# A change to a kernel

A Trainium2 kernel in raw Bass. Each change is traced through the code before it is run; then its result is given, and at the end why.

## The inputs

From the reference program:

~~~python
D_MODEL = 2048
BATCH = 1
SEQ = 512
DEPTH = 2
GRID_W = 64
CTX_LEN = 256
D_MIX = D_MODEL
D_CONV = D_MIX // 4
D_ATTN = D_MIX // 2
D_POOL = D_MIX // 4
N_HEADS = 8
V_DIM = D_ATTN // N_HEADS
QK_DIM = V_DIM // 2
ATTN_SCALE = QK_DIM ** -0.5
Q_BLOCK = 128
CONV_W = 3
POOL_WINDOWS = (2, 4, 8, 16)
N_POOL_GROUPS = 4
POOL_GROUP = D_POOL // N_POOL_GROUPS
ROPE_THETA = 10000.0
LN_EPS = 1e-5
RMS_EPS = 1e-5
DEEPNORM_ALPHA = (2 * DEPTH) ** 0.25
DEEPNORM_BETA = (8 * DEPTH) ** -0.25
SPLIT_SIZES = (D_CONV, D_CONV, D_CONV, D_CONV, D_ATTN, D_ATTN, D_ATTN, D_ATTN, D_POOL, D_POOL)
SPLIT_POINTS = tuple(int(s) for s in np.cumsum(SPLIT_SIZES)[:-1])
D_IN = sum(SPLIT_SIZES)
ATT_K_OFF = 4 * D_CONV + D_ATTN
ATT_V_END = 4 * D_CONV + 3 * D_ATTN
DEPTH_2 = 1
D_MIX_2 = D_MODEL
HEAD_DIM = 64
D_ATTN_2 = D_MIX_2 // 2
D_CONV_2 = D_MIX_2 - D_ATTN_2
N_Q_HEADS = D_ATTN_2 // HEAD_DIM
N_KV_HEADS = 4
GQA_GROUP = N_Q_HEADS // N_KV_HEADS
D_KV = N_KV_HEADS * HEAD_DIM
def setup_inputs(seed=0):
    out = dict(first_inputs(seed))
    for name, value in second_inputs(seed + 1).items():
        if name != "x":
            out[name + "_2"] = value
    return out
def setup_inputs(seed=0):
    import zlib
    import numpy as np
    out = dict(_drawn_inputs(seed))
    spreads = {}
    factors = {'ctx': 4.619,
     'b_mod': 6.473,
     'lam_q1': 8.0,
     'lam_k1': 8.0,
     'lam_q2': 8.0,
     'lam_k2': 8.0,
     'subln_g': 52.34,
     'pool_scale': 58.128,
     'sinks_2': 21.111,
     'rel_bias_2': 3.016}
    for name, (base, spread) in spreads.items():
        noise = np.random.default_rng([zlib.crc32(name.encode()), seed]).standard_normal(out[name].shape)
        drawn = base * np.exp(spread * noise) if base else spread * noise
        out[name] = __import__('jax').numpy.asarray(drawn.astype(out[name].dtype))
    for name, factor in factors.items():
        out[name] = (out[name] * factor).astype(out[name].dtype)
    return out
~~~

## The kernel

This version passes the check below. Parts that the changes do not touch are left out, as marked.

~~~python
import math
from contextlib import ExitStack
import numpy as np
import concourse.bass as bass
from concourse import mybir
F32 = mybir.dt.float32
F32R = mybir.dt.float32r
BF16 = mybir.dt.bfloat16
ALU = mybir.AluOpType
ACT = mybir.ActivationFunctionType
AX_X = mybir.AxisListType.X
P = 128
D = 2048
KT = D // P
SEQ, CTX = 512, 256
# ... lines 16 to 18 left out
PAD = max(WINDOWS) // 2
# ... lines 20 to 49 left out
TILE0 = {}
_at = 0
for _n, _i, _t in STREAM:
    TILE0[_n] = _at
# ... lines 54 to 72 left out
class At:
    def __init__(self, c, k=0, i=0):
        if isinstance(i, int):
            c, k, i = c + k * i, 0, 0
        self.c, self.k, self.i = c, k, i
    def __add__(self, n):
        return At(self.c + n, self.k, self.i)
    def __sub__(self, n):
        return self + -n
    @property
    def odd(self):
        assert self.k % 2 == 0
        return self.c % 2
    @property
    def half(self):
        assert self.k % 2 == 0
        return At(self.c // 2, self.k // 2, self.i)
    def times(self, n):
        return At(self.c * n, self.k * n, self.i)
    @property
    def val(self):
        return self.i * self.k + self.c if self.k else self.c
def build(nc, A, out):
    with ExitStack() as ctx:
# ... lines 97 to 101 left out
        def sem(name, credit=0):
            s = ctx.enter_context(nc.semaphore(name))
            credits[id(s)] = credit
            return s
# ... lines 106 to 110 left out
        h_hi = sb("h_hi", KT * SEQ, F32R)
        h_lo = sb("h_lo", KT * SEQ, F32R)
        xy = sb("xy", KT * SEQ)
# ... lines 114 to 120 left out
        qb = sb("qb", SEQ)
# ... lines 122 to 127 left out
        t2 = sb("t2", SEQ)
# ... lines 129 to 141 left out
        S = psum("S", 2048)
        pv = psum("pv", 512)
# ... lines 144 to 150 left out
        mod0_sums, mod0_cols = misc, pv
        x_quarters = tuple(t.rearrange("p (k t) -> p k t", t=SEQ) for t in (gates[:, 0:4 * SEQ], c_ctx_row[:, 0:4 * SEQ]))
        whole = (evt, ev[3])
        whole_early = (evt, t2)
        c_rows = ((gates[:, 2048:2048 + D // 2], crow[:, :]),
                  (c_ctx_row[:, 0:D // 2], c_ctx_row[:, D // 2:D]),
                  (gates[:, 2048:2048 + D // 2], crow[:, :]))
        product = vtok[:, 768:1024].bitcast(BF16)
        xy3 = xy[:, :].rearrange("p (k t) -> p k t", t=SEQ)
        maps = [work[:, (SEQ + CTX) * m:(SEQ + CTX) * (m + 1)] for m in range(2)]
        a_t = work[:, 1536:1536 + 6 * SEQ]
# ... lines 162 to 168 stand in the diff
        POOL_FIRST, DVE_LAST = 11, 12
        last_dev = (pv[:, 0:SEQ // 2], misc[:, 0:SEQ // 2])
        POOLW = 2096
        s2 = [work[:, 1024 * e:1024 * (e + 1)] for e in range(2)]
        k2 = work[:, 2048:3072]
# ... lines 174 to 224 left out
        hhi_done = sem("hhi_done")
        hlo_done = sem("hlo_done", 2)
# ... lines 227 to 252 left out
        r_done = sem("r_done", 4)
        mean_done = sem("mean_done")
        d_ready = sem("d_ready")
        sq_ready = sem("sq_ready")
        sq_used = sem("sq_used", 4)
        sq_added = sem("sq_added", 1)
# ... lines 259 to 264 stand in the diff
        b_used = sem("b_used", 1)
        s2_ready = sem("s2_ready")
        m2_ready = sem("m2_ready")
        e2_done = sem("e2_done")
        p2_ready = sem("p2_ready")
        t2_done = sem("t2_done")
# ... lines 271 to 283 left out
        rest_done = sem("rest_done", 2)
# ... lines 285 to 291 left out
        def shown(s, n):
            n = (n if isinstance(n, At) else At(n)) + credits[id(s)]
            assert n.c > 0 or n.k, "a wait for nothing"
            return n.val
# ... lines 296 to 298 left out
        def vec(name, c=0, n=1):
            a = VEC_AT[name]
            return vecs[:, bass.ds(c + a, n)]
# ... lines 302 to 314 left out
        def early_x(k):
            return tile(xy, k, SEQ)
        def tile(t, k, T):
            return t[:, bass.ds(k * SEQ, T)]
        UPPER = KT * CTX
        H_FROM = {"c.h": 0, "c.y": UPPER, "kv1": UPPER}
        def inputs(c, t, k):
            T = CTX if c in H_FROM else SEQ
            return t[:, bass.ds(k * T + H_FROM.get(c, 0), T)]
# ... lines 324 to 328 left out
        def u_padded(is_x):
            T = SEQ if is_x else CTX
            L = T + 2 * PAD
            return xy[:, U_AT[is_x]:U_AT[is_x] + 4 * L].rearrange("p (g l) -> p g l", l=L)
        early_boxes = (work[:, 2608:2608 + 528], work[:, 2608 + 528:2608 + 2 * 528])
        early_d = work[:, 3664:3664 + SEQ]
        early_mix = S[:, SEQ:2 * SEQ]
        def part(c, k, T=SEQ):
            return xy[:, bass.ds(k * CTX + KT * CTX, CTX)] if c == "c" else tile(xy, k, T)
        def norm_buffers(c):
            if c == "c":
                return kb[:, 0:CTX], qb[:, 0:CTX], pv, [vtok[:, CTX * n:CTX * (n + 1)] for n in range(4)]
            return t2, t1, misc, [ev[0]] + [work[:, 3072 + SEQ * n:3072 + SEQ * (n + 1)] for n in range(3)]
        def loop(eng, first, last, body):
            with eng.Fori(first, last) as i:
                body(i)
# ... lines 345 to 347 left out
        H_AT = {"c.h": 0, "c.y": 16, "a.h": 32, "a.y": 48, "kv1": 64, "b.h": 80, "b.y": 96, "g.h": 112,
# ... lines 349 to 351 left out
        LN_AT = {"c": 0, "a": 16, "b": 32, "cln": 48, "g": 56}
# ... lines 353 to 372 left out
        def _(sp):
# ... lines 374 to 395 left out
            for e in range(M0_STEPS):
# ... lines 397 to 407 left out
                sp.dma_start(xy[:, s * D:(s + 1) * D], A["wm0"][e:e + 1]).then_inc(m0_landed[s], 16)
# ... lines 409 to 440 left out
        def _(pool):
# ... lines 442 to 496 left out
            def residual(c, phase, x):
                T = TOK.get(c, SEQ)
                def body(i, begun=False, last=False):
                    for p in range(4):
# ... lines 501 to 510 left out
                        pool.dma_start((qb, kb)[p % 2][:, 0:T],
# ... lines 512 to 526 left out
            def store(c, dst, count):
                pool.wait_ge(x_ready, shown(x_ready, count))
                pool.dma_start(dst, xy3 if c != "c" else xy[:, KT * CTX:].rearrange("p (k t) -> p k t", t=CTX))\
                    .then_inc(x_st, 16)
            grant(pool, rest_done)
# ... lines 532 to 549 left out
            pool.wait_ge(hlo_done, shown(hlo_done, H_AT["c.h"] + KT))
# ... lines 551 to 588 left out
            pool.wait_ge(x_st, shown(x_st, 32))
            pool.wait_ge(dve_phase, shown(dve_phase, after("bconv")))
            c_row(2)
            head_step("b")
            pool.wait_ge(dve_phase, shown(dve_phase, after("bhead")))
            pool_weights(1)
# ... lines 595 to 603 stand in the diff
            pool.wait_ge(dve_phase, shown(dve_phase, after("kv2")))
            def biases(i):
                pool.wait_ge(b_used, shown(b_used, At(0, 1, i)))
                pool.sem_inc(pool_step, 1)
                for e in range(2):
                    rows = bass.AP(bias_d.tensor, i * (2 * P * 384) + (e * P * 384 + BLOCK - 1), [[383, P], [1, 256]])
# ... lines 610 to 615 left out
            for h in range(2):
                pool.wait_ge(last_rest_ready, shown(last_rest_ready, h + 1))
                for k in range(8, KT):
                    x = tile(xy, k, SEQ)[:, TOKENS[h]]
                    nc.gpsimd.tensor_tensor(x, x, t1[:, TOKENS[h]], ALU.subtract).then_inc(last_rest_done, 1)
                if h == 0:
                    for k in range(POOL_FIRST, KT):
                        x = tile(xy, k, SEQ)[:, TOKENS[0]]
                        pool.wait_ge(n_ready, shown(n_ready, LN_AT["g"] + k + 1))
                        nc.gpsimd.tensor_scalar(x, x, vec("ln_g2", k), vec("ln_b2", k), ALU.mult, ALU.add)\
                            .then_inc(pool_out, 1)
        @block.scalar
        def _(act):
            def f(out, in_, func=ACT.Copy, **kw):
                return nc.scalar.activation(out, in_, func, **kw)
# ... lines 631 to 645 left out
            def modulate_pair(c, src, T, scale, bias, i, normed=None, to=whole):
                for s in range(2):
                    k = i * 2 + s
                    if normed is not None:
                        act.wait_ge(n_ready, shown(n_ready, At(normed + s + 1, 2, i)))
                    if s == 0 or normed is not None:
                        act.wait_ge(hlo_done, shown(hlo_done, At(H_AT[c] + s - 1, 2, i)))
                        f(to[s][:, 0:T], src(k), ACT.Identity, scale=scale(k), bias=bias(k))
                    f(inputs(c, h_hi, k), src(k), ACT.Identity, scale=scale(k), bias=bias(k)).then_inc(hhi_done, 1)
            def modulate(c, src, T, scale, bias, first=0, last=KT, normed=None, to=whole):
                loop(act, first // 2, last // 2, lambda i: modulate_pair(c, src, T, scale, bias, i, normed, to))
            def split_y(c, T, first=0, last=KT):
                def body(i):
                    for s in range(4):
                        f(tile(h_hi, i * 4 + s, T), part(c, i * 4 + s, T)).then_inc(hhi_done, 1)
                loop(act, first // 4, last // 4, body)
            def half_and_tanh(x, half, th):
                f(half, x, ACT.Copy, scale=0.5)
                return f(th, x, ACT.Tanh, scale=0.5)
# ... lines 665 to 693 left out
            def heads(c):
# ... lines 695 to 697 left out
                def inverse_root(i):
# ... lines 699 to 702 left out
                    f(t2[:, 0:T], misc[:, 0:T], ACT.Ln, scale=1.0 / P, bias=eps[:, 0:1]).then_inc(var_ready, 1)
                    act.drain()
                    f(t2[:, 0:T], t2[:, 0:T], ACT.Exp, scale=-0.5).then_inc(sd_done, 1)
                def exps(i, p):
# ... lines 707 to 709 left out
                    for m in range(2):
                        e = f(maps[m][:, 0:NK], S[:, 1024 * m:1024 * m + NK], ACT.Exp,
                              bias=small[:, m:m + 1], accum_out=small[:, 2 + m:3 + m])
                    e.then_inc(exp_done, 1)
                def projected(i, p):
# ... lines 715 to 723 left out
                    if p == 0:
                        f(ev[0][:, 0:T], x, scale=QK ** -0.5).then_inc(acc_free, 1)
# ... lines 726 to 729 left out
                def attention_evac(i, p):
# ... lines 731 to 733 left out
                    f(a_t[:, 0:NK // P * T].rearrange("p (k t) -> p k t", t=T)[:, :, P * p:P * (p + 1)],
                      S[:, 0:NK].rearrange("p (k q) -> p k q", q=P)).then_inc(at_evac, 1)
# ... lines 736 to 738 left out
                def squared(i, osq):
                    act.wait_ge(pv_done, shown(pv_done, At(h0, 1, i)))
                    f(osq[:, 0:T], pv[:, 0:T], ACT.Square).then_inc(osq_done, 1)
# ... lines 742 to 845 left out
            def y_high(c, n):
                k = FIRST_OUT[c][n]
                T = TOK[c]
                f(inputs("c.y", h_hi, k) if c == "c" else tile(h_hi, k, T), part(c, k, T)).then_inc(hhi_done, 1)
# ... lines 850 to 877 left out
            def in_place(p):
                for n in range(4 * p, 4 * p + 4):
                    f(ctx_tile(n), ctx_tile(n), ACT.Identity, scale=mod(3, 1, n), bias=mod(3, 0, n))
            def kv1_high(k):
                f(inputs("kv1", h_hi, k), ctx_tile(k)).then_inc(hhi_done, 1)
            def project_out(c, phase, which):
                T = TOK.get(c, SEQ)
                def body(i, split=True):
                    for p in range(4):
# ... lines 887 to 891 left out
                        f(ev[p][:, 0:T], acc[a.odd][:, 0:T], scale=mod(which, 2, i * 4 + p)).then_inc(acc_free, 1)
                        for n in early_pairs(c, i, p):
                            act.wait_ge(early_x_land, shown(early_x_land, 8 * KT))
                            modulate_pair("a.h", early_x, SEQ, *by_set(0), n, to=whole_early)
# ... lines 896 to 934 left out
            def inverse_deviation(c, to=t2):
                act.wait_ge(dev_ready, shown(dev_ready, ST_NO[c] + 1))
                f(t2[:], t2[:], ACT.Ln, bias=eps[:, 0:1])
                act.drain()
                f(to[:], t2[:], ACT.Exp, scale=-0.5).then_inc(ln_sd, 1)
            def squares_to_add(c, T, g, base=0):
                to = norm_buffers(c)[3]
                act.wait_ge(sq_added, shown(sq_added, At(D_AT[c], 4, g)))
                for n in range(4):
                    act.wait_ge(d_ready, shown(d_ready, At(D_AT[c] + n + 1, 4, g)))
                    f(to[n][:, 0:T], part(c, base + g * 4 + n, T), ACT.Square).then_inc(sq_ready, 1)
            def deviation(c, T, count):
                _, var, bank, _ = norm_buffers(c)
                log_and_exp()
                act.wait_ge(sq_used, shown(sq_used, SQ_AT[c] + 1))
                f(var[:, 0:T], bank[:, 0:T], ACT.Ln, scale=1.0 / (count * P), bias=eps[:, 0:1])
                act.drain()
# ... lines 952 to 958 stand in the diff
            grant(act, acc_free, exp_done, at_evac, var_ready, vt_evac, t2_evac)
            act.wait_ge(vecs_land, shown(vecs_land, 16))
            f(t1[:, 0:48], vec("c0", 0, 48), ACT.Tanh, scale=0.5).then_inc(setup_act, 1)
            act.wait_ge(setup_dve, shown(setup_dve, 2))
            f(small[:, 4:8], small[:, 0:4], ACT.Exp).then_inc(setup_act, 1)
# ... lines 964 to 968 left out
            def early_high(q):
# ... lines 970 to 974 left out
                for n in range(4):
                    k = 4 * q + n
                    f(h_hi[:, x_place(n)], x_quarters[q % 2][:, n, :], scale=mod(0, 1, k)).then_inc(e_hi, 1)
                    f(h_hi[:, ctx_place(n)], ctx_tile(k), scale=mod(1, 1, k)).then_inc(e_hi, 1)
# ... lines 979 to 1012 left out
            for g in range(4):
                f(u_padded(True)[:, g, PAD:PAD + SEQ], S[:, SEQ * g:SEQ * (g + 1)]).then_inc(u_evac, 1)
            for c, layer, l in (("c", 0, 0), ("a", 0, 0), ("b", 2, 1)):
                T = TOK[c]
                which = {"c": 1, "a": 0, "b": 2}[c]
                if c == "a":
                    act.wait_ge(x_land, shown(x_land, 8 * KT))
                    hi(At(TILE0["aconv"] + 1))
                    act.wait_ge(tile_done, shown(tile_done, TILE0["aconv"]))
                    act.wait_ge(r_done, shown(r_done, 16))
                    modulate("a.h", late_x, SEQ, *by_set(0), KT // 2, KT)
                if c == "b":
                    hi(At(TILE0["bconv"] + 1))
                    act.wait_ge(tile_done, shown(tile_done, TILE0["bconv"]))
                    modulate("b.h", early_x, SEQ, *by_set(2), KT // 2, KT)
                conv(c)
                heads(c)
                if c == "b":
                    pooling(c)
                    act.wait_ge(tile_done, shown(tile_done, TILE0[c + "out"]))
# ... lines 1033 to 1036 left out
                if c == "a":
                    hi(At(TILE0["kv1"] + 1), (1,))
# ... lines 1039 to 1064 left out
                    for i in range(5, 7):
                        kv1(i, early=True)
                    kv1(7)
                if c == "b":
                    hi(At(TILE0["glu"] + 1), (1,))
                    log_and_exp()
# ... lines 1071 to 1079 stand in the diff
                f(t2[:], work[:, 1:1 + SEQ], scale=vec("dw", c * TAPS + 1)).then_inc(taps_begun, 1)
            def glu(i, first=False):
                if not first:
                    act.wait_ge(x_st, shown(x_st, 64))
                for p in range(6):
                    ch, q = p // 3, p % 3
                    j, a = j_at("glu", i, p), a_at("glu", i, p)
# ... lines 1087 to 1091 left out
                    elif q < 2:
                        act.wait_ge(conv_done, shown(conv_done, At(CONV0["glu"] + ch, 2, i)))
# ... lines 1094 to 1097 left out
                    if q == 0:
                        f(ev[0][:], x, scale=0.5).then_inc(acc_free, 1)
                    elif q == 1:
                        f(evt[:], x, ACT.Tanh, scale=0.5).then_inc(acc_free, 1)
# ... lines 1102 to 1105 left out
            glu(0, first=True)
            loop(act, 1, 4, glu)
# ... lines 1108 to 1122 left out
            def conv_silu(i):
                us = [tile(xy, i * 2 + (6 + s), SEQ) for s in range(2)]
                for s in range(2):
                    act.wait_ge(n_ready, shown(n_ready, At(LN_AT["cln"] + s - 1, 2, i)))
                    act.wait_ge(u2_ready, shown(u2_ready, At(s - 3, 2, i)))
                    f(us[s], us[s], ACT.Identity, scale=vec("cln_g", i * 2 + (s - 2)), bias=vec("cln_b", i * 2 + (s - 2)))
# ... lines 1129 to 1136 left out
            def pw_input(k):
                act.wait_ge(half_done, shown(half_done, j_at("attn2", 7, 1) + 1))
                f(tile(h_hi, 8 + k, SEQ), tile(xy, 8 + k, SEQ)).then_inc(hhi_done, 1)
            def attn2(i, proj=True, attn=True, silu=False, gate=True):
                for p in range(2):
# ... lines 1142 to 1144 left out
                    if not attn and p == 0:
                        value_columns(1)
                        act.wait_ge(conv_done, shown(conv_done, CONV0["glu"] + 8))
# ... lines 1148 to 1151 left out
                    if attn and p == 0:
                        for e in range(2):
                            act.wait_ge(m2_ready, shown(m2_ready, At(e - 1, 2, i)))
                            o = 8 + 12 * e
                            for b in range(4):
                                s = s2[e][:, 256 * b + (P if b == 0 else 0):256 * (b + 1)]
                                f(s, s, ACT.Exp, bias=small[:, o + b:o + b + 1],
                                  accum_out=small[:, o + 4 + b:o + 5 + b])
                            f(small[:, o + 8:o + 12], small[:, o:o + 4], ACT.Exp,
                              bias=sink[:, bass.ds(i * 2 + (e - 2), 1)]).then_inc(e2_done, 1)
# ... lines 1162 to 1164 left out
                    if attn and p == 1:
                        for e in range(2):
                            act.wait_ge(t2_done, shown(t2_done, At(e - 1, 2, i)))
                            f(s2[e][:, P:1024], S[:, 1024 * e + P:1024 * (e + 1)]).then_inc(t2_evac, 1)
                    if silu and p == 1:
                        conv_silu(i)
                    if proj and p == 0:
                        act.wait_ge(tile_done, shown(tile_done, j + 1))
                        f(qb[:], acc[a.odd][:, :], scale=QK ** -0.5).then_inc(acc_free, 1)
# ... lines 1174 to 1184 left out
            def pw(i):
                for t in range(2):
                    j = j_at("pw", i, t)
                    hi(j + 1)
                    for s in range(2):
# ... lines 1190 to 1197 left out
                        f(ev[s][:], acc[a.odd][:, :], ACT.Identity,
                          bias=vec("b_pw", i * 4 + m)).then_inc(acc_free, 1)
                for s in range(4):
                    f(tile(h_hi, i * 4 + s, SEQ), tile(xy, i * 4 + s, SEQ)).then_inc(hhi_done, 1)
            loop(act, 0, 2, pw)
            act.wait_ge(dve_phase, shown(dve_phase, after("pw")))
            act.wait_ge(tile_done, shown(tile_done, TILE0["out2"]))
# ... lines 1205 to 1207 left out
            for k in (6, 7):
                act.wait_ge(old_ready, shown(old_ready, 8 * ST_NO["g"] + k + 1))
                act.wait_ge(ssq_added, shown(ssq_added, 16 * ST_NO["g"] + k + 3))
                f(ev[(k + 6) % 4][:], tile(xy, k, SEQ), ACT.Square).then_inc(ssq_ready, 1)
            def new_square(h, m):
# ... lines 1213 to 1215 left out
                f(ev[n % 4][:, TOKENS[h]], tile(xy, 14 + m, SEQ)[:, TOKENS[h]], ACT.Square).then_inc(ssq_ready, 1)
            def last_inverse(h):
# ... lines 1218 to 1222 left out
                f(last_dev[h], t2[:, TOKENS[h]], ACT.Exp, scale=-0.5).then_inc(ln_sd, 1)
            def last_affine(h, first, last):
                for k in range(first, last):
                    x = tile(xy, k, SEQ)[:, TOKENS[h]]
                    act.wait_ge(n_ready, shown(n_ready, LN_AT["g"] + KT * h + k + 1))
                    f(x, x, ACT.Identity, scale=vec("ln_g2", k), bias=vec("ln_b2", k)).then_inc(x_ready, 1)
# ... lines 1229 to 1237 left out
        def _(pe):
            mm = nc.tensor.matmul
            def product(o, j, ks, w_k0=0, split_before=None, beside=None, at=0, beside_n=3, stride=None):
                for n, k in enumerate(ks):
# ... lines 1242 to 1245 left out
                    if split_before is not None:
                        pe.wait_ge(hlo_done, shown(hlo_done, split_before + k + 1))
# ... lines 1248 to 1261 left out
            def pair_block(o, j, h, t, k, at=0):
# ... lines 1263 to 1265 left out
                if t == 0:
                    pe.wait_ge(hlo_done, shown(hlo_done, h + k + 1))
# ... lines 1268 to 1318 left out
            def mod0_step(e, slot):
# ... lines 1320 to 1323 left out
                to = mod0_sums
# ... lines 1325 to 1329 left out
            def mod0_transposes(g):
                to, row = mod0_cols, ev[g % 2]
# ... lines 1332 to 1512 left out
            def project_out(c, phase, last_head=None):
                T = TOK.get(c, SEQ)
                def first_tile():
# ... lines 1516 to 1519 left out
                    for n, k in enumerate(FIRST_OUT[c]):
# ... lines 1521 to 1524 left out
                        pe.wait_ge(hlo_done, shown(hlo_done, H_AT[c + ".y"] + n + 1))
# ... lines 1526 to 1580 left out
            def mean(c, T):
                pe.wait_ge(rsum_ready, shown(rsum_ready, LN_NO[c] + 1))
                mm(pv[:, 0:T], ones[:], t1[:, 0:T], start=True, stop=True).then_inc(mean_done, 1)
# ... lines 1584 to 1591 left out
            FIRST_EARLY, KEPT = 4, 5
            at = 0
            for e in range(M0_STEPS):
# ... lines 1595 to 1603 left out
                if e >= FIRST_EARLY:
                    to = (len(early) - KEPT) * (e - FIRST_EARLY + 1) // (M0_STEPS - FIRST_EARLY)
# ... lines 1606 to 1636 left out
            def glu(i, first=False):
# ... lines 1638 to 1640 left out
                    weight_tile(j_at("glu", i, p), a_at("glu", i, p), SEQ, h2)
# ... lines 1642 to 1728 left out
        def _(dve):
            tt, ts, stt = nc.vector.tensor_tensor, nc.vector.tensor_scalar, nc.vector.scalar_tensor_tensor
# ... lines 1731 to 1736 left out
            def lo(j, halves=(0, 1)):
                for h in halves:
                    dve.wait_ge(hi_done, shown(hi_done, j.times(2) + (h + 1)))
                    s = slice(j.odd * D + h * D // 2, j.odd * D + (h + 1) * D // 2)
                    tt(w_lo[:, s], raw[:, s], w_hi[:, s].bitcast(F32), ALU.subtract).then_inc(lo_done, 1)
# ... lines 1742 to 1746 left out
            def modulated(c, T, i, to=whole):
                for s in range(2):
                    dve.wait_ge(hhi_done, shown(hhi_done, At(H_AT[c] + s + 1, 2, i)))
                    tt(inputs(c, h_lo, i * 2 + s), to[s][:, 0:T], inputs(c, h_hi, i * 2 + s).bitcast(F32),
                       ALU.subtract).then_inc(hlo_done, 1)
# ... lines 1752 to 1757 left out
            def modulate(c, src, T, scale, bias, first=0, last=KT):
                loop(dve, first // 2, last // 2, lambda i: modulate_pair(c, src, T, scale, bias, i))
            def split_y(c, T, first=0, last=KT):
                loop(dve, first // 4, last // 4, lambda i: split_four(c, T, i))
            def split_four(c, T, i):
                for s in range(4):
                    k = i * 4 + s
                    dve.wait_ge(hhi_done, shown(hhi_done, At(H_AT[c] + s + 1, 4, i)))
                    tt(tile(h_lo, k, T), part(c[0], k, T), tile(h_hi, k, T).bitcast(F32),
                       ALU.subtract).then_inc(hlo_done, 1)
# ... lines 1768 to 1871 left out
            def heads(c, l):
# ... lines 1873 to 1878 left out
                def head_norm(i):
# ... lines 1880 to 1883 left out
                    stt(y, t2[:, 0:T], vec(f"subln{l}"), y, ALU.mult, ALU.mult).then_inc(y_done, 1)
# ... lines 1885 to 1898 left out
                def gated(i):
                    dve.wait_ge(acc_free, shown(acc_free, a_at(phase, i, 3) + 1))
                    stt(part(c, i + 4, T), evt[:, 0:T], 1.0, ev[3][:, 0:T], ALU.add, ALU.mult).then_inc(gate_used, 1)
# ... lines 1902 to 2034 left out
            def early_pool(n):
                if n:
# ... lines 2037 to 2039 left out
                    to = u_padded(True)[:, g, PAD:PAD + SEQ] if is_x else part("c", 12 + g, CTX)
                    ts(to, early_mix[:, 0:T], vec("pool_s0", g), None, ALU.mult).then_inc(y_pre, 1)
# ... lines 2042 to 2048 left out
            def pool_gated(c, g):
# ... lines 2050 to 2055 left out
                stt(y, th[:, 0:T], 1.0, y, ALU.add, ALU.mult).then_inc(pool_done, 1)
            def y_low(c, n):
                k, T = FIRST_OUT[c][n], TOK[c]
                high, low = (inputs("c.y", t, k) if c == "c" else tile(t, k, T) for t in (h_hi, h_lo))
                dve.wait_ge(hhi_done, shown(hhi_done, H_AT[c + ".y"] + n + 1))
                tt(low, part(c, k, T), high.bitcast(F32), ALU.subtract).then_inc(hlo_done, 1)
# ... lines 2062 to 2107 left out
            def kv1_low(k):
                dve.wait_ge(hhi_done, shown(hhi_done, H_AT["kv1"] + k + 1))
                tt(inputs("kv1", h_lo, k), ctx_tile(k), inputs("kv1", h_hi, k).bitcast(F32), ALU.subtract).then_inc(hlo_done, 1)
            def project_out(c, phase, alpha, which=None):
# ... lines 2112 to 2139 left out
                def shifted(i, tiles=range(4)):
                    for p in tiles:
# ... lines 2142 to 2158 left out
                        tt(old, old, t2[:], ALU.subtract).then_inc(old_ready, 1)
# ... lines 2160 to 2172 left out
                        stt(new, acc[a.odd][:, :], mod(which, 2, 8 + k), x, ALU.mult, ALU.add).then_inc(acc_free, 1)
# ... lines 2174 to 2177 left out
                def last_tiles():
                    lo(j_at(phase, 3, 3))
                    for k in (6, 7):
                        old, x = part(c, k), (qb, kb)[k % 2][:, 0:SEQ]
                        tt(old, old, t2[:], ALU.subtract).then_inc(old_ready, 1)
                        dve.wait_ge(xin_land[k % 2], shown(xin_land[k % 2], (R_AT[c] // 2 + 8) * 16))
                        stt(x, x, alpha, t2[:], ALU.mult, ALU.subtract)
                        add_square(k + 5)
                    add_square(13)
                    def evacuated(h, m):
                        a, cols = a_at(phase, 3, 2 + m), TOKENS[h]
                        new, x = part(c, 14 + m)[:, cols], (qb, kb)[m][:, cols]
                        dve.wait_ge(part_done, shown(part_done, 2 * h + m + 1))
                        stt(new, acc[a.odd][:, cols], mod(which, 2, 14 + m), x, ALU.mult, ALU.add).then_inc(part_out, 1)
# ... lines 2192 to 2200 left out
                    def variance(h):
# ... lines 2202 to 2206 left out
                        stt(t2[:, cols], last_sums[h][0], 1.0 / D, t1[:, cols], ALU.mult, ALU.mult)
                        dve.drain()
                        dve.wait_ge(stat_done, shown(stat_done, 2 * ST_NO[c] + 2 * h + 2))
                        stt(t2[:, cols], last_sums[h][1], 1.0 / D, t2[:, cols], ALU.mult, ALU.subtract)\
                            .then_inc(dev_ready, 1)
                        for k in range(8):
                            x = part(c, k)[:, cols]
                            stt(x, last_sums[h][0], -1.0 / D, x, ALU.mult, ALU.add)
                    def scaled_part(h, first, last):
                        dve.wait_ge(ln_sd, shown(ln_sd, LN_NO[c] + h + 1))
                        dve.drain()
                        for k in range(first, last):
# ... lines 2219 to 2221 left out
                            tt(x, x, last_dev[h], ALU.mult).then_inc(n_ready, 1)
# ... lines 2223 to 2233 left out
                    for k in range(DVE_LAST, KT):
                        x = part(c, k)[:, TOKENS[1]]
                        ts(x, x, vec("ln_g2", k), vec("ln_b2", k), ALU.mult, ALU.add).then_inc(dve_out, 1)
# ... lines 2237 to 2241 left out
                else:
# ... lines 2243 to 2256 left out
                    dve.sem_inc(dsum_ready, 1)
                    if c == "a":
                        for n in range(12, KT):
                            kv1_low(n)
                        lo(At(TILE0["kv1"] + 1), (1,))
# ... lines 2262 to 2267 stand in the diff
                ts(t1[:], stats[0], 1.0 / D, None, ALU.mult)
                dve.drain()
                tt(t2[:], t1[:], t1[:], ALU.mult)
                dve.drain()
                dve.wait_ge(stat_done, shown(stat_done, 2 * ST_NO[c] + 2))
                stt(t2[:], stats[1], 1.0 / D, t2[:], ALU.mult, ALU.subtract).then_inc(dev_ready, 1)
            def less_rest(k, n):
                for m in range(n):
                    x = tile(xy, k + m, SEQ)
                    tt(x, x, t1[:], ALU.subtract)
            def scaled(k, n, dev=t2):
                for m in range(n):
                    x = tile(xy, k + m, SEQ)
                    tt(x, x, dev[:], ALU.mult).then_inc(n_ready, 1)
            def less_mean(c, T, count):
                mean = norm_buffers(c)[0]
                dve.wait_ge(mean_done, shown(mean_done, LN_NO[c] + 1))
                ts(mean[:, 0:T], pv[:, 0:T], 1.0 / (count * P), None, ALU.mult)
                dve.drain()
            def centre(c, T, g, base=0):
                for n in range(4):
                    x = part(c, base + g * 4 + n, T)
                    tt(x, x, norm_buffers(c)[0][:, 0:T], ALU.subtract).then_inc(d_ready, 1)
# ... lines 2291 to 2296 left out
            def normalise(c, T, base, count, i=0):
                var = norm_buffers(c)[1]
                dve.wait_ge(ln_sd, shown(ln_sd, LN_NO[c] + 1))
                def scale(i, N):
                    for n in range(N):
                        x = part(c, i * N + (base + n), T)
                        tt(x, x, var[:, 0:T], ALU.mult).then_inc(n_ready, 1)
                if count <= 4:
                    scale(i, count)
                else:
                    loop(dve, 0, count // 4, lambda i: scale(i, 4))
# ... lines 2308 to 2310 left out
            grant(dve, lo_done, hlo_done, sq_added, ssq_added, mod_used, conv_done, qk_ready, gate_used, y_done, r_done, b_used,
# ... lines 2312 to 2314 left out
            stt(t2[:, 0:48], t1[:, 0:48], 1.0, vec("c0", 0, 48), ALU.add, ALU.mult)
            dve.drain()
            ts(csil[:], t2[:, 0:48], 0.5, None, ALU.mult)
            ts(csil0.rearrange("p (k n) -> p n k", n=32)[:, 0:2, :],
               t2[:, 0:2 * KT].rearrange("p (n k) -> p n k", n=2), 0.5, None, ALU.mult)
            dve.drain()
            dve.sem_inc(setup_dve, 1)
            def mod0_add(g):
# ... lines 2323 to 2328 left out
                for w in range(2):
                    to = modc[:, 48 * w + 16 * what + 4 * Q:48 * w + 16 * what + 4 * (Q + 1)]
                    stt(to, part_sums.rearrange("p (s w) -> p w s", w=2)[:, w, :], float(what),
                        vec("b_mod0", 16 * what + 4 * Q, 4), ALU.add, ALU.add)
                dve.drain()
                dve.sem_inc(m0_mod, 1)
            def early_low(q):
                x_place, ctx_place = early_place(q)
                for n in range(4):
                    k = 4 * q + n
                    for m, (to, x) in enumerate(((x_place(n), x_quarters[q % 2][:, n, :]), (ctx_place(n), ctx_tile(k)))):
                        dve.wait_ge(e_hi, shown(e_hi, 8 * q + 2 * n + m + 1))
                        last = stt(h_lo[:, to], x, mod(m, 1, k), h_hi[:, to].bitcast(F32), ALU.mult, ALU.subtract)
# ... lines 2342 to 2359 left out
            for name in ("cln_g", "cln_b"):
                s = vec(name, 0, 8)
                ts(s, s, 0.5, None, ALU.mult)
            dve.wait_ge(setup_pe, shown(setup_pe, 1))
            tt(bias_row[:], bias_row[:], S[0:16, 3 * SEQ:3 * SEQ + 384], ALU.add).then_inc(setup_dve, 1)
            lo(At(0))
# ... lines 2366 to 2369 left out
            lo(At(1))
            early_low(1)
            mod0_add(2)
            lo(At(2))
            early_low(2)
            mod0_add(3)
            lo(At(3))
# ... lines 2377 to 2379 left out
            lo(j_at("cconv", 0, 0))
# ... lines 2381 to 2387 left out
            lo(j_at("cconv", 0, 1))
# ... lines 2389 to 2392 left out
            for c, l in (("c", 0), ("a", 0), ("b", 1)):
                T = TOK[c]
                if c == "a":
                    dve.wait_ge(x_land, shown(x_land, 8 * KT))
                    lo(At(TILE0["aconv"] + 1))
                    modulate("a.h", late_x, SEQ, *by_set(0), KT // 2, KT)
                    less_mean("c", CTX, KT)
                    nc.vector.memset(norm_buffers("c")[1], 0.0)
                if c == "b":
                    lo(At(TILE0["bconv"] + 1))
                    modulate("b.h", early_x, SEQ, *by_set(2), KT // 2, KT)
# ... lines 2404 to 2412 left out
                if c == "a":
# ... lines 2414 to 2418 left out
                    def kv1_norm(i):
                        lo(j_at("kv1", i, 0) + 1)
                        less_rest(i * 4 - 4, 4)
                        lo(j_at("kv1", i, 1) + 1)
# ... lines 2423 to 2425 left out
                        scaled(i * 4 - 4, 4)
# ... lines 2427 to 2434 left out
                    phase_done("kv1")
                if c == "b":
                    dve.wait_ge(stat_done, shown(stat_done, 2 * ST_NO["b"] + 1))
                    ts(t1[:], stats[0], 1.0 / D, None, ALU.mult)
                    dve.drain()
                    dve.sem_inc(rest_ready, 1)
# ... lines 2441 to 2460 stand in the diff
            dve.drain()
            TAP_PARTS = (range(2, 10), range(10, 20), range(20, TAPS))
            def taps(c, part, begun, between=None):
                u = tile(xy, c + 8, SEQ)
                if part == 0:
                    dve.wait_ge(taps_begun, shown(taps_begun, begun))
                for tap in TAP_PARTS[part]:
                    if between is not None and tap == 26:
                        between()
                    w = vec("dw", c * TAPS + tap)
# ... lines 2471 to 2473 left out
                    o = t2[:] if tap % 2 else u
                    stt(o, x, w, o, ALU.mult, ALU.add)
                if part == 2:
                    dve.drain()
                    tt(u, u, t2[:], ALU.add)
# ... lines 2479 to 2481 left out
            def glu(i, first=False):
                for ch in range(2):
                    for q in range(3):
                        lo_next(j_at("glu", i, 3 * ch + q), 3 * ch + q, first)
                        if ch or not first:
                            taps(i * 2 + (ch - 1), q, At(ch, 2, i))
                    dve.wait_ge(acc_free, shown(acc_free, a_at("glu", i, 3 * ch + 1) + 1))
                    stt(work[:, TAPS - 1:TAPS - 1 + SEQ], evt[:], 1.0, ev[0][:], ALU.add, ALU.mult).then_inc(conv_done, 1)
                    dve.drain()
                    dve.wait_ge(acc_free, shown(acc_free, a_at("glu", i, 3 * ch + 2) + 1))
                    stt(gates[:, bass.ds(i * 1024 + 512 * ch, SEQ)], ev[3][:], 1.0, ev[2][:],
                        ALU.add, ALU.mult).then_inc(gs_done, 1)
            glu(0, first=True)
            loop(dve, 1, 4, glu)
            for p in range(3):
                lo(j_at("kv2", 0, p) + 1)
                taps(7, p, 8, between=lambda: lo(j_at("kv2", 0, 3) + 1))
# ... lines 2499 to 2510 left out
            def conv_silu(i):
                for s in range(2):
                    dve.wait_ge(th_done, shown(th_done, At(s - 1, 2, i)))
                    u = tile(xy, i * 2 + (6 + s), SEQ)
                    stt(u, ev[2 * s][:], 1.0, u, ALU.add, ALU.mult).then_inc(u2_ready, 1)
            def gate2(i):
                dve.wait_ge(acc_free, shown(acc_free, a_at("attn2", i, 1) + 1))
                stt(tile(xy, i, SEQ), evt[:], 1.0, ev[3][:], ALU.add, ALU.mult).then_inc(gate_used, 1)
            def attn2(i, proj=True, attn=True, silu=False, gate=True):
                B = ev[1][:, :].rearrange("p (e k) -> p e k", e=2)
                for p in range(2):
                    if proj:
                        lo(j_at("attn2", i, p) + 1)
                    if not attn and p == 0:
                        cln_squares()
                    if attn and p == 0:
                        dve.wait_ge(b_ld, shown(b_ld, At(0, 32, i)))
                        dve.wait_ge(pv2_done, shown(pv2_done, At(-1, 1, i)))
                        for e in range(2):
                            o = 8 + 12 * e
                            dve.wait_ge(s2_ready, shown(s2_ready, At(e - 1, 2, i)))
                            last = tt(s2[e][:, P:256], S[:, 1024 * e + P:1024 * e + 256], B[:, e, P:256], ALU.add)
                            last = tt(s2[e][:, 256:1024].rearrange("p (b k) -> p b k", b=3),
                                      S[:, 1024 * e + 256:1024 * (e + 1)].rearrange("p (b k) -> p b k", b=3),
# ... lines 2535 to 2562 left out
                if not proj:
                    for k in range(8):
                        dve.wait_ge(hhi_done, shown(hhi_done, H_AT["pw"] + k + 1))
                        tt(tile(h_lo, 8 + k, SEQ), tile(xy, 8 + k, SEQ), tile(h_hi, 8 + k, SEQ).bitcast(F32),
                           ALU.subtract).then_inc(hlo_done, 1)
                    gate2(i - 1)
                    dve.drain()
                if attn:
                    dve.wait_ge(pv2_done, shown(pv2_done, At(0, 1, i)))
                    y = tile(xy, i - 1, SEQ)
                    tt(y, pv[:, :], y, ALU.mult).then_inc(y2_done, 1)
# ... lines 2574 to 2603 left out
def edge_table():
    T = 64
    out = np.zeros((4, 16), np.float32)
    for g, w in enumerate(WINDOWS):
        for e in range(16):
            t = e if e < 8 else T - 16 + e
            lo, hi = max(t - w // 2, 0), min(t + w - w // 2, T)
# ... lines 2611 to 2623 left out
def kernel(x, c, ctx, c_ctx, w_mod, b_mod, w_in, conv_w, lam_q1, lam_k1, lam_q2, lam_k2, subln_g,
# ... lines 2625 to 2661 left out
    vec = {"b_mod0": cols(b_mod[0]), "b_mod1": cols(b_mod[1]), "b_mod2": cols(b_ada_2),
# ... lines 2663 to 2698 left out
~~~

## The check

Each version is built for the chip and then run in the instruction-level simulator with its race detector on. The run must end, and the outputs must be finite and agree with the reference within bounds. A version can fail by a data race, a semaphore race, a deadlock, NaN or inf, wrong values, a read of memory that it has not written, or a refusal by the build. The simulator fills memory that was never written with NaN and refuses most reads of bytes that still belong to an earlier tile.

## Change 1, to the kernel above

~~~diff
--- before.py
+++ after.py
@@ -162,7 +162,7 @@
         last_osq = a_t[:, 0:SEQ]
         ssq = work[:, 4096:4608]
         stats = (S[:, 0:SEQ], S[:, SEQ:2 * SEQ])
-        whole_glu = (S[:, 2 * SEQ:3 * SEQ], S[:, 3 * SEQ:4 * SEQ])
+        scaled_glu = [S[:, SEQ * n:SEQ * (n + 1)] for n in (2, 3, 0, 1)]
         TOKENS = (slice(0, SEQ // 2), slice(SEQ // 2, SEQ))
         last_sums = tuple((S[:, 2 * SEQ * h:2 * SEQ * h + SEQ // 2], S[:, 2 * SEQ * h + SEQ:2 * SEQ * h + 3 * SEQ // 2])
                           for h in range(2))
@@ -259,6 +259,8 @@
         sqsum_ready = sem("sqsum_ready")
         ln_sd = sem("ln_sd")
         n_ready = sem("n_ready")
+        b_dev_kept = sem("b_dev_kept")
+        b_normed = sem("b_normed")
         x_ready = sem("x_ready")
         x_st = sem("x_st")
         b_ld = sem("b_ld")
@@ -595,9 +597,14 @@
             pool.wait_ge(dve_phase, shown(dve_phase, after("bpool")))
             residual("b", "bout", x1_d)
             pool.wait_ge(rest_ready, shown(rest_ready, 1))
-            for k in range(4, KT):
+            for k in range(2, KT):
                 x = tile(xy, k, SEQ)
                 nc.gpsimd.tensor_tensor(x, x, t1[:], ALU.subtract).then_inc(rest_done, 1)
+            pool.wait_ge(b_dev_kept, shown(b_dev_kept, 1))
+            for k in (*range(8, KT), *range(8)):
+                x = tile(xy, k, SEQ)
+                pool.wait_ge(n_ready, shown(n_ready, LN_AT["b"] + k + 1))
+                nc.gpsimd.tensor_tensor(x, x, qb[:], ALU.mult).then_inc(b_normed, 1)
             for first, last, n in ((8, 12, 4), (12, KT, 8), (0, 8, KT)):
                 pool.wait_ge(x_ready, shown(x_ready, 32 + n))
                 pool.dma_start(x2_d[:, first:last], xy3[:, first:last]).then_inc(u_place if first == 8 else x_st, 16)
@@ -952,7 +959,10 @@
                 f(var[:, 0:T], var[:, 0:T], ACT.Exp, scale=-0.5).then_inc(ln_sd, 1)
             def norm_affine(c, T, layer, first=0, last=KT):
                 def body(i):
-                    act.wait_ge(n_ready, shown(n_ready, At(LN_AT[c] + 1, 1, i)))
+                    if c == "b":
+                        act.wait_ge(b_normed, shown(b_normed, At(-7 if first >= 8 else 9, 1, i)))
+                    else:
+                        act.wait_ge(n_ready, shown(n_ready, At(LN_AT[c] + 1, 1, i)))
                     f(part(c, i, T), part(c, i, T), ACT.Identity, scale=vec(f"ln_g{layer}", i),
                       bias=vec(f"ln_b{layer}", i)).then_inc(x_ready, 1)
                 loop(act, first, last, body)
@@ -1071,9 +1081,11 @@
                     act.wait_ge(rest_ready, shown(rest_ready, 1))
                     f(t2[:], t1[:], ACT.Square).then_inc(mean_sq, 1)
                     inverse_deviation("b", pv)
+                    f(qb[:], t2[:], ACT.Exp, scale=-0.5).then_inc(b_dev_kept, 1)
             act.wait_ge(tile_done, shown(tile_done, TILE0["glu"]))
-            modulate("g.h", lambda i: tile(xy, i, SEQ), SEQ, lambda k: vec("c0", k), lambda k: vec("c1", k),
-                     normed=LN_AT["b"], to=whole_glu)
+            for k in range(KT):
+                act.wait_ge(n_ready, shown(n_ready, LN_AT["b"] + k + 1))
+                f(inputs("g.h", h_hi, k), scaled_glu[k % 4], ACT.Identity, bias=vec("c1", k)).then_inc(hhi_done, 1)
             def first_taps(c, done):
                 act.wait_ge(conv_done, shown(conv_done, done + CONV0["glu"]))
                 f(tile(xy, c + 8, SEQ), work[:, 0:SEQ], ACT.Identity, scale=vec("dw", c * TAPS), bias=vec("dw_b", c))
@@ -2262,6 +2274,8 @@
                     add_square(15)
                     dve.drain()
                     dve.sem_inc(ssum_ready, 1)
+                    if c == "b":
+                        lo(At(TILE0["glu"] + 1), (1,))
                 phase_done(phase)
             def finish_stats(c):
                 dve.wait_ge(stat_done, shown(stat_done, 2 * ST_NO[c] + 1))
@@ -2441,20 +2455,25 @@
                     dve.wait_ge(stat_done, shown(stat_done, 2 * ST_NO["b"] + 2))
                     dve.wait_ge(mean_sq, shown(mean_sq, 1))
                     stt(t2[:], stats[1], 1.0 / D, t2[:], ALU.mult, ALU.subtract).then_inc(dev_ready, 1)
-                    for k in range(4):
+                    for k in range(2):
                         x = tile(xy, k, SEQ)
                         stt(x, stats[0], -1.0 / D, x, ALU.mult, ALU.add)
             dve.wait_ge(ln_sd, shown(ln_sd, LN_NO["b"] + 1))
             dve.drain()
-            scaled(0, 2, pv)
-            def next_pair(i):
-                dve.wait_ge(rest_done, shown(rest_done, At(-2, 2, i)))
-                scaled(i * 2, 2, pv)
-                modulated("g.h", SEQ, i - 1, whole_glu)
-            loop(dve, 1, 4, next_pair)
-            lo(At(TILE0["glu"] + 1), (1,))
-            loop(dve, 4, KT // 2, next_pair)
-            modulated("g.h", SEQ, KT // 2 - 1, whole_glu)
+            def scaled_and_gained(k):
+                if k >= 2:
+                    dve.wait_ge(rest_done, shown(rest_done, k - 1))
+                stt(scaled_glu[k % 4], tile(xy, k, SEQ), vec("c0", k), pv[:, :], ALU.mult, ALU.mult).then_inc(n_ready, 1)
+            def shifted_low(k):
+                dve.wait_ge(hhi_done, shown(hhi_done, H_AT["g.h"] + k + 1))
+                stt(inputs("g.h", h_lo, k), scaled_glu[k % 4], vec("c1", k), inputs("g.h", h_hi, k).bitcast(F32),
+                    ALU.add, ALU.subtract).then_inc(hlo_done, 1)
+            scaled_and_gained(0)
+            scaled_and_gained(1)
+            for k in range(KT):
+                shifted_low(k)
+                if k + 2 < KT:
+                    scaled_and_gained(k + 2)
             dve.drain()
             nc.vector.memset(work[:, 0:TAPS - 1], 0.0)
             nc.vector.memset(t1[:], 0.0)
~~~

### Trace

1. Hunks in order.
   - `whole_glu` (S banks 2, 3) becomes `scaled_glu`, S banks 2, 3, 0, 1.
   - New semaphores `b_dev_kept` and `b_normed`.
   - Pool subtracts t1 from tiles 2..15 (was 4..15), then waits `b_dev_kept` and multiplies xy tiles 8..15, 0..7 by qb.
   - `norm_affine` for "b" waits on `b_normed`.
   - ACT writes qb from t2. Its glu modulation reads `scaled_glu[k % 4]` with bias c1 into h_hi.
   - DVE takes `lo(At(TILE0["glu"] + 1), (1,))` at the end of `project_out("b")`.
   - DVE centres tiles 0, 1 only, then runs `scaled_and_gained` and `shifted_low`.

2. `rest_done` counts. The credit is 2 and `grant(pool, rest_done)` supplies it. Pool now raises it 14 times, tile k being the (k-1)th. DVE waits `k - 1`: k=2 waits 1 (shown 3), k=9 waits 8, k=15 waits 14. Each names exactly its own tile. Tiles 0 and 1 are centred by DVE itself, and `ln_sd` plus `dve.drain()` precede their reading. The counts agree.

3. Is it too early for Pool to alter tiles 2 and 3? `rest_ready` rises after `stat_done` reaches 2*ST_NO+1 (the sum is finished). The squares were added before `ssum_ready`, as the printed `add_square(15)`, drain, `sem_inc` show. Pool meets tiles 2 and 3 in the same state as tile 4.

4. PSUM ring. DVE issues scaled 0 (bank 2), scaled 1 (bank 3), low 0, scaled 2 (bank 0), low 1, scaled 3 (bank 1), low 2, scaled 4 (bank 2). Could scaled 4 overwrite bank 2 while ACT reads tile 0? low 0 waited for `hhi_done` of tile 0, which ACT raises on completing that read. In the middle, scaled 10 (bank 0) follows low 8, whose bank 0 user is tile 8 itself; `hhi_done` of tile 8 was waited for. At the end, scaled 15 (bank 1) follows low 13, and low 14 and low 15 only read. Overwriting is closed by these waits.

5. Bank collisions. While DVE writes tile k+2, ACT can be reading only tile k+1: tile k is proved done and k+2 is not announced. While DVE reads tile k in low k, ACT can be on k+1. These are different banks. pv is a fifth bank that DVE alone reads after `ln_sd`. The PSUM page of the Trainium skill asks for guarding by bank and quadrant between engines, and these pairs satisfy it.

6. Same-engine read after write on DVE: low k reads what scaled k wrote. The Trainium skill's VectorE page warns that DRAIN alone does not protect this. Here `n_ready` rises on completion of scaled k, ACT waits for it, and DVE waits for ACT's `hhi_done`, so a semaphore chain covers the pair.

7. Does the first DVE write to banks 2, 3 come too soon, since ACT's `tile_done` wait no longer stands before it? DVE has waited for both `stat_done` values and `ln_sd`. PE raised the second stat after its bout work, and ACT's earlier S reads precede its `ln_sd` instruction. Banks 0 and 1 hold `stats`, whose printed readers are all DVE instructions before scaled 2. The writes are ordered.

8. Operands. `scaled_and_gained`: xy in SBUF, pointer scalar c0, pv in PSUM, float32 output to PSUM; one PSUM tensor input. `shifted_low`: one PSUM input, h_hi in SBUF, output in SBUF. Pool touches xy, t1 and qb, all SBUF. Arithmetic: high = round(x·c0·r + c1), low = (x·c0·r + c1) − high, the former value apart from rounding order. These forms are legal and the result keeps its meaning.

9. Who writes c0 and c1 is in left-out lines. ACT used both before; DVE's reads come after `ln_sd`, so ACT's earlier work is included. Nothing printed puts another writer there.

10. qb. The latest earlier users are the residual DMAs and DVE's reads and in-place writes of the landed data. ACT writes qb after `dev_ready`, which DVE raises behind all that. Pool reads qb only after `b_dev_kept`. The next printed writer is ACT's `f(qb[:], acc...)` in `attn2`; ACT's own b affine waits reach `b_normed` 16 first, although its call lines are left out. t2 is read twice by ACT after `act.drain()`, and its next writer is ACT's `first_taps`, DVE following `taps_begun`. The buffer life holds.

11. Pool in-place products. Tile k waits `LN_AT["b"] + k + 1` = 33+k, so DVE has finished reading it. For k ≥ 2 the earlier Pool subtraction is inside the same chain through `rest_done`. ACT no longer reads xy for modulation. The product on Pool therefore has no open reader.

12. `b_normed` indices. Tiles 8..15 are increments 1..8: i=8 waits 1, i=12 waits 5, i=15 waits 8. Tiles 0..7 are 9..16: i=0 waits 9, i=7 waits 16. Stores want `x_ready` 36, 40, 48 for 8..11, 12..15, 0..7, in agreement with that split.

13. Could the waits form a cycle? Pool subtractions need `rest_ready` only. DVE scaled needs those, ACT needs DVE's `n_ready`, DVE low needs ACT, and Pool products need DVE. ACT reaches affine after its 16 tiles. No edge returns.

14. Moved `lo`. It waits for `hi_done` of half 1 of tile glu+1. ACT's `hi(..., (1,))` stands before its `rest_ready` wait, and `ssum_ready` is already raised, so PE and ACT can proceed. It is still the next lo after half 0 and before glu's `lo_next`. It parallels the "a" branch's `lo` for kv1, except that that one stands before `ssum_ready` is raised. Lines inside `hi` are left out, but no printed wait there needs `phase_done("bout")`.

15. h_hi and h_lo reuse. ACT keeps `tile_done` of TILE0["glu"] before its first write; DVE writes h_lo only after `hhi_done`. `hhi_done`, `hlo_done` and `n_ready` each still gain 16. The final `memset(t1)` follows `rest_done` 14 and `mean_sq`. Totals and lifetimes stay consistent.

16. Weighing: no fault was found. The riskiest new access is DVE writing `scaled_glu[(k+2) % 4]` beside ACT's reads, closed by `dve.wait_ge(hhi_done, ...)` in `shifted_low`. Remaining doubt sits in the left-out `hi`, the `norm_affine` calls and the writers of c0. The forecast is a pass.

Verdict before the run: it passes the check (chance of passing: 85 in 100).

### Result

The version passed the check. It also gave the right result on a Trainium2 chip.

## Why change 1 passed

A near version failed with a data race:

~~~text
RaceCondition: Single-core race (core 0)
WRITE(S) without proper synchronization with prior op READ(S) which is DVE instruction #2335, but this WRITE is only synchronized with DVE instructions through #2333.
Prior Instruction I-22484 : DVE TensorScalarPtr wait:S[hhi_done]>=113 out=[dt.float32r@h_lo_set:[[8192, 128], [1, 512]]] in=[dt.float32@S_set+1024:[[2048, 128], [1, 512]], dt.float32@vecs_set+570:[[602, 128], [1, 1]], dt.float32@h_hi_set:[[8192, 128], [1, 512]]] op0=AluOpType.add reverse0=False op1=AluOpType.subtract reverse1=False apply_transpose=False is_tensor_scalar_addr=False is_scalar_tensor_tensor=True is_tensor_tensor_scan=False negate_second_output=False  update:S[hlo_done]++1
[cut]
~~~

From that version to this one:

~~~diff
--- before.py
+++ after.py
@@ -163,5 +163,5 @@
         ssq = work[:, 4096:4608]
         stats = (S[:, 0:SEQ], S[:, SEQ:2 * SEQ])
-        scaled_glu = (S[:, 2 * SEQ:3 * SEQ], S[:, 3 * SEQ:4 * SEQ])
+        scaled_glu = [S[:, SEQ * n:SEQ * (n + 1)] for n in (2, 3, 0, 1)]
         TOKENS = (slice(0, SEQ // 2), slice(SEQ // 2, SEQ))
         last_sums = tuple((S[:, 2 * SEQ * h:2 * SEQ * h + SEQ // 2], S[:, 2 * SEQ * h + SEQ:2 * SEQ * h + 3 * SEQ // 2])
@@ -1086,5 +1086,5 @@
             for k in range(KT):
                 act.wait_ge(n_ready, shown(n_ready, LN_AT["b"] + k + 1))
-                f(inputs("g.h", h_hi, k), scaled_glu[k % 2], ACT.Identity, bias=vec("c1", k)).then_inc(hhi_done, 1)
+                f(inputs("g.h", h_hi, k), scaled_glu[k % 4], ACT.Identity, bias=vec("c1", k)).then_inc(hhi_done, 1)
             def first_taps(c, done):
                 act.wait_ge(conv_done, shown(conv_done, done + CONV0["glu"]))
@@ -2464,8 +2464,8 @@
                 if k >= 2:
                     dve.wait_ge(rest_done, shown(rest_done, k - 1))
-                stt(scaled_glu[k % 2], tile(xy, k, SEQ), vec("c0", k), pv[:, :], ALU.mult, ALU.mult).then_inc(n_ready, 1)
+                stt(scaled_glu[k % 4], tile(xy, k, SEQ), vec("c0", k), pv[:, :], ALU.mult, ALU.mult).then_inc(n_ready, 1)
             def shifted_low(k):
                 dve.wait_ge(hhi_done, shown(hhi_done, H_AT["g.h"] + k + 1))
-                stt(inputs("g.h", h_lo, k), scaled_glu[k % 2], vec("c1", k), inputs("g.h", h_hi, k).bitcast(F32),
+                stt(inputs("g.h", h_lo, k), scaled_glu[k % 4], vec("c1", k), inputs("g.h", h_hi, k).bitcast(F32),
                     ALU.add, ALU.subtract).then_inc(hlo_done, 1)
             scaled_and_gained(0)
~~~

The easiest place to break is DVE's reuse of a `scaled_glu` bank that DVE itself read in `shifted_low`. The calls run scaled 0, scaled 1, low 0, scaled 2, low 1, scaled 3, low 2, scaled 4.

In the near version `scaled_glu[k % 2]` made scaled 2 write the bank low 0 had just read. The message gives that reader as `S[hhi_done]>=113`, reading `S_set+1024`, which is low 0 (112 + 0 + 1), DVE #2335. The write is likely scaled 2. It is synchronized only through #2333, likely scaled 0: ACT raises 113 after waiting for scaled 0's `n_ready`, and nothing covers low 0 itself.

With `scaled_glu[k % 4]`, scaled 4 is the next writer of low 0's bank. Before it, low 2 waits for `hhi_done` 115. ACT raises that after `n_ready` of scaled 2, which stands behind low 0 in DVE order. In general scaled k+2 is ordered behind scaled k, and the bank's last DVE reader, low k-2, precedes scaled k. A ring of four therefore suffices.

The deciding rule comes from the message: a DVE write over bytes that an earlier DVE instruction reads needs a synchronization reaching that read. The VectorE page measures same-engine read after write, not this order. The near version on a chip is not run.

The trace in hindsight. The forecast was right, but the trace never tested the hazard that the near version shows. Step 4 came closest. It closes reuse for ACT's read ("which ACT raises on completing that read") and leaves out DVE's own read in low 0. The chain through `n_ready` of scaled 2 and `hhi_done` 115 is what covers it.
Step 4 is also false in "whose bank 0 user is tile 8 itself". Tile 8 has 8 % 4 = 0, bank 2; scaled 10 uses bank 0, last used by tile 6.
Step 16 names the right wait but weighs it only "beside ACT's reads".
Step 9 (writers of c0 and c1), step 10 (the `norm_affine` calls) and step 14 (`hi`) rested on left-out lines. The pass settles those doubts for this version.

To carry over. When a PSUM ring is written and later read by the same DVE, check for each overwrite that some wait or an explicit drain already proves a DVE instruction at or after the last DVE read of that bank; proof that ACT finished reading is not enough for the race detector.
